# A change to a kernel

A Trainium2 kernel in raw Bass. Each change is traced through the code before it is run; then its result is given, and at the end why.

## The inputs

From the reference program:

~~~python
D_MODEL = 1024
BATCH = 1
SEQ = 1024
DEPTH = 1
DEC_BATCH = 8
DEC_SEQ = 1
PAST_LEN = 8192
PAGE_SIZE = 128
D_POOL = D_MODEL // 2
D_MLSTM = D_MODEL - D_POOL
POOL_WINDOWS = (2, 4, 8, 16)
POOL_GROUPS = len(POOL_WINDOWS)
POOL_GC = D_POOL // POOL_GROUPS
POOL_BUF = max(POOL_WINDOWS) - 1
NH = 4
DH = D_MLSTM // NH
MLSTM_CHUNK = 64
D_FF = 4 * D_MODEL
IN_DIM = D_POOL + 4 * D_MLSTM + 2 * NH
ALPHA = (2.0 * DEPTH) ** 0.25
BETA = (8.0 * DEPTH) ** -0.25
LN_EPS = 1e-5
kernel_name = "hymba_pool_mlstm_deepnorm_step"
_drawn_inputs = setup_inputs
def setup_inputs(seed: int = 0) -> dict:
    key = jax.random.key(seed)
    ks = jax.random.split(key, 24)
    nrm = jax.random.normal
    f32 = jnp.float32
    x_prompt = nrm(ks[0], (BATCH, SEQ, D_MODEL), f32)
    x_sample = nrm(ks[1], (DEC_BATCH, DEC_SEQ, D_MODEL), f32)
    state_pool = nrm(ks[2], (DEPTH, DEC_BATCH, POOL_BUF, D_POOL), f32)
    state_C = 0.5 * nrm(ks[3], (DEPTH, DEC_BATCH, NH, DH, DH), f32)
    state_n = 0.5 * nrm(ks[4], (DEPTH, DEC_BATCH, NH, DH), f32)
    state_m = nrm(ks[5], (DEPTH, DEC_BATCH, NH), f32)
    w_in = nrm(ks[6], (DEPTH, D_MODEL, IN_DIM), f32) * D_MODEL ** -0.5
    i_bias = 0.1 * nrm(ks[7], (DEPTH, NH), f32)
    f_bias = jnp.broadcast_to(jnp.linspace(3.0, 6.0, NH, dtype=f32), (DEPTH, NH)) + 0.1 * nrm(ks[8], (DEPTH, NH), f32)
    b_gate = jnp.concatenate([i_bias, f_bias], axis=-1)
    w_pool = nrm(ks[9], (DEPTH, POOL_GROUPS, POOL_GC, POOL_GC), f32) * POOL_GC ** -0.5
    pool_scale = 1.0 + 0.02 * nrm(ks[10], (DEPTH, D_POOL), f32)
    w_out = nrm(ks[11], (DEPTH, D_MODEL, D_MODEL), f32) * (D_MODEL ** -0.5) * BETA
    ln1_g = 1.0 + 0.02 * nrm(ks[12], (DEPTH, D_MODEL), f32)
    ln1_b = 0.02 * nrm(ks[13], (DEPTH, D_MODEL), f32)
    w_ff1 = nrm(ks[14], (DEPTH, D_MODEL, D_FF), f32) * D_MODEL ** -0.5
    b_ff1 = 0.02 * nrm(ks[15], (DEPTH, D_FF), f32)
    w_ff2 = nrm(ks[16], (DEPTH, D_FF, D_MODEL), f32) * (D_FF ** -0.5) * BETA
    b_ff2 = 0.02 * nrm(ks[17], (DEPTH, D_MODEL), f32)
    ln2_g = 1.0 + 0.02 * nrm(ks[18], (DEPTH, D_MODEL), f32)
    ln2_b = 0.02 * nrm(ks[19], (DEPTH, D_MODEL), f32)
    return {"x_prompt": x_prompt, "x_sample": x_sample,
            "state_pool": state_pool, "state_C": state_C, "state_n": state_n, "state_m": state_m,
            "w_in": w_in, "b_gate": b_gate, "w_pool": w_pool, "pool_scale": pool_scale,
            "w_out": w_out, "ln1_g": ln1_g, "ln1_b": ln1_b, "w_ff1": w_ff1, "b_ff1": b_ff1,
            "w_ff2": w_ff2, "b_ff2": b_ff2, "ln2_g": ln2_g, "ln2_b": ln2_b}
def setup_inputs(seed=0):
    import zlib
    import numpy as np
    out = dict(_drawn_inputs(seed))
    spreads = {}
    factors = {'pool_scale': 21.752,
     'ln1_g': 2.777,
     'b_ff1': 4.704,
     'b_ff2': 18.593,
     'ln2_g': 8.333,
     'ln2_b': 8.223,
     'ln1_b': 6.832}
    for name, (base, spread) in spreads.items():
        noise = np.random.default_rng([zlib.crc32(name.encode()), seed]).standard_normal(out[name].shape)
        drawn = base * np.exp(spread * noise) if base else spread * noise
        out[name] = jnp.asarray(drawn.astype(out[name].dtype))
    for name, factor in factors.items():
        out[name] = (out[name] * factor).astype(out[name].dtype)
    return out
~~~

## The kernel

This version passes the check below. Parts that the changes do not touch are left out, as marked.

~~~python
from contextlib import ExitStack
import concourse.bass as bass
from concourse import mybir
F32, F32R = mybir.dt.float32, mybir.dt.float32r
ACT = mybir.ActivationFunctionType
ALU = mybir.AluOpType
AX = mybir.AxisListType
P = 128
SEQ, NS = 1024, 8
D = 1024
KC = D // P
NT = SEQ + NS
NBLK = 3
BLK = NT // NBLK
NH, DH = 4, 128
WINDOWS = (2, 4, 8, 16)
NBUF = max(WINDOWS) - 1
# ... lines 18 to 21 left out
HALF = NT // 2
# ... lines 23 to 27 left out
UW = 256
ALPHA = 2.0 ** 0.25
EPS = 1e-5
TILES = [(BLK * b + P * j, min(P, BLK - P * j)) for b in range(NBLK) for j in range(3)]
PROJ = [("A", 0), ("B", 0), ("A", 1), ("B", 1), ("A", 2), ("B", 2), ("A", 3), ("B", 3), ("U", 1), ("U", 0)]
U_OUT = 1 + len(PROJ)
SU0, SU1 = 3, 9
NPP = 8
U_FFN = U_OUT + NBLK * (D // UW)
# ... lines 37 to 43 stand in the diff
    with ctx:
        base = (nc.sbuf_base + 63) // 64 * 64
        R = {}
        def at(name, shape, off, dt=F32):
            size = 4
            for s in shape[1:]:
                size *= s
            R[name] = off + size
            return nc.alloc_sbuf_tensor_at(name, shape, dt, offset=base + off)
        XROW = NT * 4
        o_xh, o_xl, o_r1 = 0, KC * XROW, 2 * KC * XROW
        o_r2 = 3 * KC * XROW
        o_raw = 4 * KC * XROW
# ... lines 57 to 59 left out
        XH = at("x_hi", [P, KC, NT], o_xh, F32R)
        XL = at("x_lo", [P, KC, NT], o_xl, F32R)
        Y = at("y_acc", [P, KC, NT], o_r1)
        RAW = at("w_raw", [P, 2, KC * UW], o_raw)
        WH = at("w_hi", [P, 2, KC * UW], o_wh, F32R)
        WL = at("w_lo", [P, 2, KC * UW], o_wl, F32R)
# ... lines 66 to 77 left out
        SH = [at(f"s_hi{q}", [P, 4, 4 * P], o_raw + SLOT * q + 14336, F32R) for q in range(2)]
# ... lines 79 to 88 left out
        SPN = at("state_pool_nat", [P, 4 * P], o_r2 + 3 * XROW + 16384)
        CN = at("const_nat", [P, P], o_r2 + 3 * XROW + 16384 + 2048)
        SPT = at("state_pool_T", [P, 4, NS, NBUF], o_r2 + 4096)
        row = lambda name, ch: at(name, [P, NT], o_r1 + ch * XROW)
        RC = row("gate_rows", 0)
        TI, TF, TBS = row("row_i", 1), row("row_f", 2), row("row_b", 3)
# ... lines 95 to 106 left out
        WSUM = put("win_state", [P, 4, NS])
# ... lines 108 to 126 left out
        CST = put("const_T", [P, 92])
# ... lines 128 to 130 left out
        o_ring = R["t4_place_b"] - 4 * P * 8
        WS = at("w_sum", [P, 2, KC * UW], o_wl)
        RL = at("w_raw_lo", [P, 2, KC * UW], o_raw, F32R)
        o_t3 = o_r2 + 6 * XROW
        def t_rows(name, rows, off):
            return at(name, [P, rows, BLK], off), at(name + "_r", [P, rows, BLK], off, F32R)
        TY, TYR = t_rows("t_rows", 12, o_r1)
        TR, TRR = t_rows("t_rows_b", 6, o_t3)
        TW, TWR = t_rows("t_rows_c", 3, R["win_a"] - 4 * (8 + NT))
        TB4, TB4R = t_rows("t_rows_d", 2, o_ring)
# ... lines 141 to 146 stand in the diff
        RP = at("state_qC", [P, P], R["probs"] - 1024)
        HC = at("h_blk", [P, 2, 4, BLK], o_fa + 4096)
        HT = at("h_unit", [P, 2, NT], o_fa)
        TMP = at("up_tmp", [P, 2, HALF], o_fa + 2 * XROW)
        TU = at("t_out", [P, 2, HALF], o_fa + 2 * XROW + 2 * HALF * 4)
# ... lines 152 to 163 left out
        two = [ctx.enter_context(nc.psum_tensor(f"bank{i}", [P, 2, 512], F32)) for i in range(4)]
        bank = [two[i // 2][:, i % 2, :] for i in range(8)]
        PA, PC, PD = [two[2], two[0]], two[3], two[1]
        B_, S_, T_, D_, N_ = bank[3:8]
        def sem(name):
            return ctx.enter_context(nc.semaphore(name))
        raw_in = [sem("raw_in0"), sem("raw_in1")]
        hi_done, lo_done = sem("hi_done"), sem("lo_done")
        gemm_done, gemm_read = sem("gemm_done"), sem("gemm_read")
        x_in = [sem(f"x_in{t}") for t in range(len(TILES))]
        small_in, bias_in, consts = sem("small_in"), sem("bias_in"), sem("consts")
        xT_ready, x_hi, x_lo = sem("xT_ready"), sem("x_hi_done"), sem("x_lo_done")
        stT_ready, stT_read = sem("stT_ready"), sem("stT_read")
        act_row, dve_row = sem("act_row"), sem("dve_row")
        colT, colT_read = sem("colT"), sem("colT_read")
        pool_step, smp_kept, wsum_ready = sem("pool_step"), sem("smp_kept"), sem("wsum_ready")
        s_ready, kvT_ready = sem("s_ready"), sem("kvT_ready")
        rows_out, bc_in = sem("rows_out"), [sem(f"bc_in{x}") for x in range(2)]
        dC_ready, num_ready = sem("dC_ready"), sem("num_ready")
        E_ready, Em_ready, v_ready = sem("E_ready"), sem("Em_ready"), sem("v_ready")
        hn_ready, P_ready, kw_ready, qi_ready = sem("hn_ready"), sem("P_ready"), sem("kw_ready"), sem("qi_ready")
        C_ready, den_ready, r_ready, y_ready = sem("C_ready"), sem("den_ready"), sem("r_ready"), sem("y_ready")
        ncol_ready, state_out = sem("ncol_ready"), sem("state_out")
# ... lines 187 to 193 stand in the diff
        kvs_T, kvs_read = sem("kvs_T"), sem("kvs_read")
        C_new, c_out = sem("C_new"), sem("c_out")
        pooled, mixed, mixed_read = sem("pooled"), sem("mixed"), sem("mixed_read")
        nat_T, nat_read, nat_out, outs = sem("nat_T"), sem("nat_read"), sem("nat_out"), sem("outs")
# ... lines 198 to 224 left out
        def wslot(t, s):
            return t[:, (s + 1) % 2, :].rearrange("p (k n) -> p k n", k=KC)
        def gslot(t):
            return t[:, 1, 0:KC * GATE_ROWS].rearrange("p (k n) -> p k n", k=KC)
# ... lines 229 to 290 left out
        def t_part(x, lo, k0, k1, raw=False):
# ... lines 292 to 310 left out
        def blk(b):
            return slice(BLK * b, BLK * (b + 1))
        w_in_v = a["w_in"][0].rearrange("(k p) n -> p k n", p=P)
# ... lines 314 to 316 left out
        hs_v = nc.dram_tensor("h_first", (FG // P, P, NT), F32, kind="Internal").ap().rearrange("c p n -> p c n")
        ops_v = nc.dram_tensor("h_ops", (NOP, NSU, P, HALF), F32, kind="Internal").ap().rearrange("x u p n -> x p u n")
        w2q_v = w2_v[:, 4:32, :].rearrange("p (u e) n -> p u e n", e=2)
        W2R, W2L, W2H = [DR[0], DR[5]], [DL[0], DL[5]], [DL[1], DL[3]]
        G1, B1, B2, PS, BF = 0, 8, 16, 24, 28
        n0T = CST[:, 60:92].rearrange("p (b h) -> p h b", h=NH)
        pr, sa = slice(0, SEQ), slice(SEQ, NT)
# ... lines 324 to 330 stand in the diff
        RAW_AT.append(raw_count[U_FFN % 2] + 16)
        def ffn_raw(i):
            return raw_count[(U_FFN + i) % 2] + 16 * (i // 2 + 1)
        def token_dma(eng, tile, dram_p, dram_s, t, to_sbuf, s):
# ... lines 335 to 346 left out
        def pair(p):
            h, j = p // PAIRS, p % PAIRS
            return h, j, slice(2 * P * j, 2 * P * (j + 1))
        def gap_pair(u, i):
# ... lines 351 to 357 stand in the diff
        L2_BANK = (6, 0, 6, 0, 6, 0, 6, 0, 4)
        LN2_EARLY = {9: 0, 11: 1, 13: 2, 17: 3, 19: 4, 21: 5}
        @block.sync
        def _(sp):
            for t in range(3):
                token_dma(sp, XNAT[0:TILES[t][1], t, :], a["x_prompt"], a["x_sample"], t, True, x_in[t])
            with nc.allow_non_contiguous_dma(reason="eight gate columns"):
                sp.dma_start(wslot(RAW, 0)[:, :, 0:2 * NH], w_in_v[:, :, 2560:2568]).then_inc(raw_in[0], 16)
            for t in range(3, len(TILES)):
                token_dma(sp, XNAT[0:TILES[t][1], t, :], a["x_prompt"], a["x_sample"], t, True, x_in[t])
# ... lines 368 to 376 left out
            def block1(t, x):
                return t[:, 0:4, blk(1)].bitcast(F32), b12_d[x]
            for u in range(1, U_OUT):
                kind, j = PROJ[u - 1]
                if u == SU0 - 1:
                    sp.wait_ge(x_lo, 2 * len(TILES))
                    for x, t in enumerate((XH, XL)):
                        sb, dr = block1(t, x)
                        sp.dma_start(dr, sb).then_inc(b12_out, 16)
                if by_seven(u - 2):
                    sp.wait_ge(gemm_done, outputs_to(u - 2))
                elif u >= 2:
                    sp.wait_ge(lo_done, u - 1)
                slot = wslot(RAW, u)
                if kind == "U":
                    sp.dma_start(slot, w_in_v[:, :, UW * j:UW * (j + 1)]).then_inc(raw_in[u % 2], 16)
# ... lines 393 to 399 stand in the diff
                    sp.wait_ge(b12_out, 48)
                    sp.wait_ge(ps_done, NPP * (SU1 - 1 - SU0) + 5)
                    for x, t in enumerate((XH, XL)):
                        sb, dr = block1(t, x)
                        sp.dma_start(sb, dr).then_inc(b12_in, 16)
            for u in range(U_OUT, U_FFN):
                j = (u - U_OUT) % (D // UW)
                sp.wait_ge(lo_done, u - 1)
                sp.dma_start(wslot(RAW, u), w_out_v[:, :, UW * j:UW * (j + 1)]).then_inc(raw_in[u % 2], 16)
            for i in range(NCL):
                s = U_FFN + i
                sp.wait_ge(lo_done, s - 1)
                sp.dma_start(wslot(RAW, s), w1_v[:, :, UW * i:UW * (i + 1)]).then_inc(raw_in[s % 2], 16)
# ... lines 413 to 443 left out
            sp.wait_ge(lo_done, U_FFN + 2)
            load_unit(0, 0)
            for b in range(NBLK):
                sp.wait_ge(sq_c, 4 * (b + 1))
                sp.dma_start(hs_v[:, 0:4, blk(b)], HC[:, b % 2, :, :]).then_inc(hc_out[b % 2], 16)
            sp.wait_ge(gemm_done, N_OUT + 12)
# ... lines 450 to 477 left out
            for t in range(1, NOP * len(GROUPS)):
# ... lines 479 to 500 left out
                elif i in (5, 6) and not more:
                    cs = slice(HALF * (i - 5), HALF * (i - 4))
# ... lines 503 to 505 left out
                    sp.dma_start(HR[:, :, cs], hs_v[:, :, cs]).then_inc(h_in[i - 5], 16)
# ... lines 507 to 521 left out
        def _(pool):
# ... lines 523 to 530 left out
            for name, n in (("ln1_g", 8), ("ln1_b", 8), ("b_ff2", 8), ("pool_scale", 4), ("b_ff1", 32)):
                pool.dma_start(CN[r:r + n, :], a[name][0].rearrange("(n p) -> n p", p=P)).then_inc(small_in, 16)
                r += n
            pool.dma_start(CN[r:r + 32, :], a["state_n"][0].rearrange("b h d -> (b h) d")).then_inc(small_in, 16)
# ... lines 535 to 538 left out
            pool.wait_ge(xT_ready, 2 * len(TILES) - 1)
            pool.dma_start(SPN[0:NS * NBUF, :], a["state_pool"][0].rearrange("b r c -> (b r) c")).then_inc(small_in, 16)
            pool.wait_ge(xT_ready, 2 * len(TILES))
# ... lines 542 to 545 left out
            pool.dma_start(a["pool_s"][0, :, 0:NBUF - 1, :], a["state_pool"][0, :, 1:NBUF, :]).then_inc(outs, 16)
            def keep(h, js):
                for j in js:
                    pool.wait_ge(gemm_read, N_GATE + 12 * h + (4, 6, 10)[j])
# ... lines 550 to 558 left out
            pool.wait_ge(dve_row, ROW_NEGM)
# ... lines 560 to 563 left out
            pool.wait_ge(dve_row, ROW_Z)
# ... lines 565 to 567 left out
            for h in range(NH):
# ... lines 569 to 586 left out
                if h == NH - 2:
                    pool.wait_ge(num_ready, PAIRS * (NH - 1))
                    pool.wait_ge(gemm_done, outputs_to(SU1 - 1))
                    pool.dma_start(WP[:, :, :], a["w_pool"][0].rearrange("g c d -> c g d")).then_inc(small_in, 16)
# ... lines 591 to 593 left out
            pool.dma_start(a["pool_p"][0, 0, :, :], UN[0:NBUF, :]).then_inc(nat_out, 16)
            pool.dma_start(a["pool_s"][0, :, NBUF - 1, :], UN[NBUF:NBUF + NS, :]).then_inc(nat_out, 16)
            pool.wait_ge(nat_read, 2)
            for h in range(NH):
                pool.dma_start(a["n_s"][0, :, h, :], NN[NS * h:NS * (h + 1), :]).then_inc(nat_out, 16)
# ... lines 599 to 631 left out
        def _(act):
            A = nc.scalar.activation
            def split_hi(u):
                act.wait_ge(raw_in[u % 2], RAW_AT[u])
                if u >= 2:
                    act.wait_ge(gemm_done, outputs_to(u - 2))
                if u == 0:
                    act.wait_ge(dve_row, ROW_PAD)
                    A(gslot(WH)[:, :, 0:NH], wslot(RAW, 0)[:, :, 0:NH], ACT.Copy)
                    A(gslot(WH)[:, :, 32:32 + NH], wslot(RAW, 0)[:, :, NH:2 * NH], ACT.Copy).then_inc(hi_done, 1)
                else:
                    A(WH[:, (u + 1) % 2, :], RAW[:, (u + 1) % 2, :], ACT.Copy).then_inc(hi_done, 1)
            act.wait_ge(consts, 2)
            A(SMALL[:, 3:4], ONES[:, 0:1], ACT.Copy)
            for s in range(2 * len(TILES)):
                t0, n = TILES[s // 2]
                act.wait_ge(xT_ready, s + 1)
                A(XH[:, 4 * (s % 2):4 * (s % 2) + 4, t0:t0 + n],
# ... lines 650 to 666 stand in the diff
                n = N_GATE + 6 * (u - 1) + i
                act.wait_ge(gemm_done, n + 1)
                src = bank[n % 3][:, 0:BLK]
                if kind == "U":
                    A(Y[:, UCH[u, f], blk(b)], src, ACT.Copy).then_inc(gemm_read, 1)
                elif kind == "A":
                    if j >= 2 and i == 0:
                        act.wait_ge(smp_kept, 3 * (j - 1))
                    A(QKV[j % 2][:, f, blk(b)], src, ACT.Copy, scale=(DH ** -0.5 if f else 1.0)).then_inc(gemm_read, 1)
                elif f == 0:
# ... lines 677 to 689 stand in the diff
            act.wait_ge(dve_row, ROW_Z)
            act.wait_ge(consts, 4)
            A(RC[32:32 + NH, :], TZ[0:NH, :], ACT.Exp).then_inc(act_row, 1)
            A(RC[96:96 + NH, :], TM[0:NH, :], ACT.Exp, scale=-1.0).then_inc(act_row, 1)
            act.wait_ge(dve_row, ROW_W)
# ... lines 695 to 714 left out
            def ps_hi_12(v):
                act.wait_ge(raw_in[v % 2], RAW_AT[v])
                act.wait_ge(gemm_done, outputs_to(v - 2))
                A(by_k(place(WH, v, 0, 2)), wslot(RAW, v)[:, :, 0:P], ACT.Copy).then_inc(ps_hi, 1)
            def ps_hi_34(v):
                act.wait_ge(ps_sum, at_su(v)(4, 2))
                A(place(WH, v, 2, 2), place(WS, v, 0, 2), ACT.Copy).then_inc(hi_done, 1)
# ... lines 722 to 726 left out
            def seven(u):
# ... lines 728 to 731 left out
                def copy(f, b, src, func=ACT.Copy):
                    A(ps_out(u, f, b), src[:, 0:BLK], func, scale=k_scale if f else 1.0).then_inc(gemm_read, 1)
# ... lines 734 to 746 left out
                A(place(WH, u, 0), place(WS, u, 3), ACT.Copy).then_inc(ps_hi, 1)
# ... lines 748 to 750 left out
                A(place(WH, u, 2), place(WS, u, 2), ACT.Copy).then_inc(ps_hi, 1)
# ... lines 752 to 754 left out
                A(by_k(place(WH, u, 3)), quarter(u, 2), ACT.Copy).then_inc(ps_hi, 1)
                act.wait_ge(gemm_done, n0 + 1)
                copy(0, 2, bank[3])
                A(by_k(place(WH, u, 1)), quarter(u, 3), ACT.Copy).then_inc(ps_hi, 1)
# ... lines 759 to 768 left out
                act.wait_ge(gemm_done, n0 + 6)
# ... lines 770 to 779 left out
            def t_hi_parts(i):
# ... lines 781 to 788 left out
                elif i == 5:
                    act.wait_ge(tx_sum, N_TSUM[1])
                    A(XH[:, 0:4, blk(1)], XLS[:, 0:4, blk(1)], ACT.Copy).then_inc(tx_hi, 1)
            for u in range(1, U_OUT):
# ... lines 793 to 800 left out
                for i in range(3 if u == 1 else 0, 6):
# ... lines 802 to 810 left out
                    if u == 9 and i == 2:
                        act.wait_ge(kvs_T, 1)
                        A(SN[0:32, :, :], B_[0:32, 0:384].rearrange("p (i n) -> p i n", i=3), ACT.Copy).then_inc(kvs_read, 1)
            def cat_hi_part(b, heads):
# ... lines 815 to 821 left out
                A(XH[:, ks, blk(b)], Y[:, ks, blk(b)], ACT.Copy).then_inc(cat_hi, 1)
            for i, g in enumerate((3, 2, 1, 0)):
                for b in range(NBLK):
                    act.wait_ge(mixed, 3 * i + b + 1)
                    A(Y[:, g, blk(b)], bank[b][:, 0:BLK], ACT.Copy, scale=CST[:, PS + g:PS + g + 1]).then_inc(mixed_read, 1)
# ... lines 827 to 829 left out
            def ffn_hi(i):
                s = U_FFN + i
                act.wait_ge(raw_in[s % 2], ffn_raw(i))
                act.wait_ge(gemm_done, outputs_to(s - 2))
                A(WH[:, (s + 1) % 2, :], RAW[:, (s + 1) % 2, :], ACT.Copy).then_inc(hi_done, 1)
            def mix_evac(u, f):
                b, j = (u - U_OUT) // 4, (u - U_OUT) % 4
                n = N_PROJ + 2 * (u - U_OUT) + f
                act.wait_ge(gemm_done, n + 1)
                if f == 0 and j == 0:
                    act.wait_ge(cat_lo, 2 * b + 2)
                A(Y[:, 2 * j + f, blk(b)], bank[n % 3][:, 0:BLK], ACT.Copy).then_inc(gemm_read, 1)
# ... lines 842 to 845 left out
            def x1_T(t):
                t0, n = TILES[t]
                act.wait_ge(nT_ready, t + 1)
                for f in range(KC):
                    A(Y[:, f, t0:t0 + n], (T_, D_)[f // 4][:, P * (f % 4):P * (f % 4) + n], ACT.Identity,
                      scale=CST[:, G1 + f:G1 + f + 1], bias=CST[:, B1 + f:B1 + f + 1]).then_inc(xv_ready, 1)
                act.wait_ge(xv_ready, KC * (t + 1))
                A(XH[:, :, t0:t0 + n], Y[:, :, t0:t0 + n], ACT.Copy).then_inc(x1_hi, 1)
            for u in range(U_OUT, U_FFN):
                b, j = (u - U_OUT) // 4, (u - U_OUT) % 4
                mix_evac(u, 0)
                if u == U_OUT:
                    act.wait_ge(nat_T, 1)
                    A(UN[0:NBUF + NS, :], B_[0:NBUF + NS, :], ACT.Copy).then_inc(nat_read, 1)
# ... lines 860 to 872 left out
            def hidden(i):
                n, c, b = N_OUT + i, i % 4, i // 4
                act.wait_ge(gemm_done, n + 1)
                if i == 8:
                    act.wait_ge(hc_out[0], 16)
                A(HC[:, b % 2, c, :], bank[n % 3][:, 0:BLK], ACT.Relu, bias=CST[:, BF + c:BF + c + 1]).then_inc(gemm_read, 1)
                act.wait_ge(gemm_read, n + 1)
# ... lines 880 to 886 left out
            def up_unit(j, r, last=False):
                n, m = at_unit(j, r), at_unit(j, r + 1)
                A(SMALL[:, 4 + 2 * r:6 + 2 * r], CST[:, bass.ds(j * 4 + (BF + 2 * NCL + 2 * r), 2)], ACT.Copy).then_inc(bf_ready, 1)
# ... lines 890 to 914 left out
                A(HT[:, 1, HALF:NT], HT[:, 1, HALF:NT], ACT.Relu, bias=SMALL[:, 5 + 2 * r:6 + 2 * r]).then_inc(relu_22, 1)
                act.wait_ge(relu_22, n(1, 1))
                A(HT[:, 1, HALF:NT], HT[:, 1, HALF:NT], ACT.Square).then_inc(sq_22, 1)
# ... lines 918 to 941 left out
            def h_hi_part(t):
# ... lines 943 to 945 left out
                A(h_slot(t, XH), h_slot(t, XLS), ACT.Copy).then_inc(dh_hi, 1)
# ... lines 947 to 971 left out
            A(XH[:, 0:4, HALF:NT], XLS[:, 0:4, HALF:NT], ACT.Copy).then_inc(t_hi, 1)
# ... lines 973 to 1005 left out
            for x in range(2):
                cs = slice(HALF * x, HALF * (x + 1))
                act.wait_ge(h_in[x], 16)
                A(HH[:, :, cs], HR[:, :, cs], ACT.Copy).then_inc(h_hi, 1)
# ... lines 1010 to 1021 left out
            def l2_scaled(t):
# ... lines 1023 to 1026 left out
                for half in range(2):
                    A(OUT[t % 3][0:n, 512 * half:512 * (half + 1)], bank[L2_BANK[t] + half][0:n, :], ACT.Copy,
# ... lines 1029 to 1035 left out
            l2_root(8)
        @block.vector
        def _(dve):
            V = nc.vector
            stt = V.scalar_tensor_tensor
# ... lines 1041 to 1049 stand in the diff
                    V.tensor_tensor(WL[:, q, :], RAW[:, q, :], WH[:, q, :].bitcast(F32), ALU.subtract).then_inc(lo_done, 1)
            row_n = [0]
            def row(ins, value=None):
                row_n[0] += 1
                ins.then_inc(dve_row, 1)
# ... lines 1055 to 1061 stand in the diff
                V.memset(INV[:, j:j + 1], 1.0 / (j + 1))
            row(V.memset(INV[:, NBUF - 1:NBUF], 1.0 / NBUF), ROW_INV)
            for s in range(2 * len(TILES)):
                t0, n = TILES[s // 2]
                ks = slice(4 * (s % 2), 4 * (s % 2) + 4)
                dve.wait_ge(x_hi, s + 1)
                V.tensor_tensor(XL[:, ks, t0:t0 + n],
                                bank[3 + s % 4][:, :].rearrange("p (k n) -> p k n", k=4)[:, :, 0:n],
# ... lines 1070 to 1079 stand in the diff
            row(stt(TF[0:NH, :], TF[0:NH, :], 0.0, TZ[0:NH, :], ALU.min, ALU.subtract))
            dve.wait_ge(consts, 5)
            dve.wait_ge(bias_in, 16 * 3)
            after_rows()
            V.tensor_tensor_scan(TBS[0:NH, pr], TN[0:NH, pr], TF[0:NH, pr], 0.0, ALU.mult, ALU.add)
            V.tensor_tensor_scan(TM[0:NH, pr], TF[0:NH, pr], TI[0:NH, pr], 0.0, ALU.add, ALU.max)
            row(V.tensor_tensor(SMALL[0:NH, 16:24], TF[0:NH, sa], SMALL[0:NH, 8:16], ALU.add))
            after_rows()
            row(V.tensor_tensor(TM[0:NH, sa], SMALL[0:NH, 16:24], TI[0:NH, sa], ALU.max))
            after_rows()
            V.tensor_copy(SMALL[0:NH, 40:49], TM[0:NH, SEQ - 1:NT])
            V.memset(SMALL[0:NH, 24:25], 0.0)
            row(V.tensor_copy(SMALL[0:NH, 25:32], chunks(TM)[:, 0:NCH - 1, P - 1]), ROW_M)
            row(V.tensor_tensor(TN[0:NH, pr], TBS[0:NH, pr], TM[0:NH, pr], ALU.subtract), ROW_NEGM)
            after_rows()
            V.tensor_tensor(chunks(TZ), chunks(TN), SMALL[0:NH, 24:32].rearrange("h (c o) -> h c o", o=1)
                            .to_broadcast([NH, NCH, P]), ALU.add)
            row(V.tensor_tensor(TZ[0:NH, sa], SMALL[0:NH, 16:24], TM[0:NH, sa], ALU.subtract), ROW_Z)
            row(V.tensor_tensor(RC[0:NH, pr], TI[0:NH, pr], TBS[0:NH, pr], ALU.subtract), ROW_A)
            after_rows()
# ... lines 1100 to 1105 stand in the diff
            for i, (g, src) in enumerate(((1, last_of_chunk), (1, of_samples), (2, of_samples), (3, of_samples))):
                onehot = IDN[:, 32 * g:32 * g + NH].rearrange("p (h o) -> p h o", o=1).to_broadcast([P, NH, NS])
                ins = V.tensor_tensor(ST[:, i, :, :], src.to_broadcast([P, NH, NS]), onehot, ALU.mult)
            row(ins, ROW_RX)
            def gate_columns():
# ... lines 1111 to 1117 left out
            def gate_h(p):
                h, j, cs = pair(p)
                dve.wait_ge(s_ready, p + 2)
                V.tensor_tensor(Y[:, 4 + h, cs], S_[:, 256:512], Y[:, 4 + h, cs], ALU.mult).then_inc(y_ready, 1)
            def att1(p):
                h, j, cs = pair(p)
# ... lines 1124 to 1168 left out
            def window(g, n_out):
                w = WINDOWS[g]
                u = Y[:, g, :]
                dve.wait_ge(gemm_read, n_out)
# ... lines 1173 to 1207 left out
            def ps_sums(v):
                n = at_su(v)
                dve.wait_ge(raw_in[v % 2], RAW_AT[v])
                dve.wait_ge(gemm_done, outputs_to(v - 2))
# ... lines 1212 to 1224 left out
            def ps_lo_34(v):
                dve.wait_ge(hi_done, v + 1)
                V.tensor_tensor(place(WL, v, 0, 2), place(WS, v, 0, 2), place(WH, v, 2, 2).bitcast(F32),
                                ALU.subtract).then_inc(lo_done, 1)
            def ps_lo_sum(u, c, x, hi):
                dve.wait_ge(ps_hi, at_su(u)(5, c))
                V.tensor_tensor(place(WL, u, x), place(WS, u, x), place(WH, u, hi).bitcast(F32), ALU.subtract).then_inc(ps_lo, 1)
            def ps_lo_raw(u, c, x, hi):
                dve.wait_ge(ps_hi, at_su(u)(5, c))
                lo = wslot(RL, u)[:, 4 * (x % 2):4 * (x % 2) + 4, P * (x // 2):P * (x // 2 + 1)]
                V.tensor_tensor(lo, quarter(u, x), by_k(place(WH, u, hi)).bitcast(F32), ALU.subtract).then_inc(ps_lo, 1)
            def ps_add(u, c, f, b, product, copied, src):
                kind, j = PROJ[u - 1]
                dve.wait_ge(ps_done, at_su(u)(NPP, product))
                dve.wait_ge(gemm_read, N_GATE + 6 * (u - 1) + copied)
# ... lines 1240 to 1243 left out
                stt(y, src[:, 0:BLK], DH ** -0.5 if kind == "A" and f else 1.0, y, ALU.mult, ALU.add).then_inc(ps_added, 1)
# ... lines 1245 to 1278 left out
            def t_sums(i):
# ... lines 1280 to 1300 left out
                elif i == 4:
                    dve.wait_ge(gemm_done, N_GATE + 6 * (SU0 - 2) + 4)
# ... lines 1303 to 1307 left out
                elif i == 5:
# ... lines 1309 to 1313 left out
                    V.tensor_tensor(XL[:, 0:4, blk(1)], XLS[:, 0:4, blk(1)], x_at(0, 0, 1), ALU.subtract).then_inc(tx_lo, 1)
            for u in range(1, U_OUT):
                if u > 1 and prep_gap(u) is None:
                    split_lo(u + 1)
                if u == 2:
# ... lines 1319 to 1321 left out
                    dve.wait_ge(wsum_ready, 4)
# ... lines 1323 to 1328 left out
                if u == 9:
# ... lines 1330 to 1334 left out
                    dve.wait_ge(gemm_done, outputs_to(SU1 - 1))
# ... lines 1336 to 1404 left out
            def ln1_a(t):
# ... lines 1406 to 1410 left out
                for half in range(2):
                    cs = slice(512 * half, 512 * (half + 1))
# ... lines 1413 to 1481 left out
            def up_unit(j, r, last=False):
# ... lines 1483 to 1507 left out
                V.tensor_tensor(halves(HT[:, 0, HALF:NT]), halves(TMP[:, 1, :]), pair_sum(PD), ALU.add).then_inc(up_added, 1)
# ... lines 1509 to 1566 left out
            def h_lo_part(t):
                dve.wait_ge(dh_hi, t + 1)
                V.tensor_tensor(h_slot(t, XL), h_slot(t, XLS), h_slot(t, XH).bitcast(F32), ALU.subtract).then_inc(dh_lo, 1)
# ... lines 1570 to 1620 left out
            def last_h_lo(x):
                cs = slice(HALF * x, HALF * (x + 1))
                dve.wait_ge(h_hi, x + 1)
                V.tensor_tensor(HL[:, :, cs], HR[:, :, cs], HH[:, :, cs].bitcast(F32), ALU.subtract).then_inc(h_lo, 1)
            def add_down(m):
# ... lines 1626 to 1633 left out
                stt(y, z, CST[:, B2 + o:B2 + o + 1], y, ALU.add, ALU.add).then_inc(down_read, 1)
# ... lines 1635 to 1664 left out
            dve.wait_ge(xv_ready, KC * len(TILES))
# ... lines 1666 to 1676 left out
            dve.wait_ge(gemm_done, N_OUT + 12)
            V.tensor_tensor(XLS[:, 0:4, HALF:NT], x12, x11, ALU.subtract).then_inc(t_sum, 1)
# ... lines 1679 to 1758 left out
        def _(pe):
            def mm(out, lhsT, rhs, start=True, stop=True):
                return nc.tensor.matmul(out, lhsT, rhs, start=start, stop=stop, skip_group_check=True)
            def tr(out, in_):
                n = in_.shape[0]
                return nc.tensor.transpose(out, in_, IDN[0:n, 0:n])
            def split_product(out, w_hi, w_lo, x_hi_, x_lo_, ks, before=None):
                for i, k in enumerate(ks):
                    if before:
                        before(k)
                    mm(out, w_hi(k), x_hi_(k), i == 0, False)
                    mm(out, w_hi(k), x_lo_(k), False, False)
                    last = mm(out, w_lo(k), x_hi_(k), False, i == len(ks) - 1)
                return last
            def x_tiles(t0, t1):
                for s in range(2 * t0, 2 * t1):
                    t, half = s // 2, s % 2
                    n = TILES[t][1]
                    if half == 0:
                        pe.wait_ge(x_in[t], 32 if t == len(TILES) - 1 else 16)
                    if s >= 4:
                        pe.wait_ge(x_lo, s - 3)
                    for k in range(4):
                        last = tr(bank[3 + s % 4][:, P * k:P * k + n],
                                  XNAT[0:n, t, P * (4 * half + k):P * (4 * half + k + 1)])
# ... lines 1784 to 1791 stand in the diff
                    mm(N_[:, 0:P], IDN[:, :], IDN[:, :])
            keep_busy(8)
            for t in range(5):
                x_tiles(t, t + 1)
# ... lines 1796 to 1810 stand in the diff
                return split_product(bank[n % 3][:, 0:BLK], lambda k: wslot(WH, u)[:, k, cs], lambda k: wslot(WL, u)[:, k, cs],
                                     lambda k: XH[:, k, blk(b)], lambda k: XL[:, k, blk(b)], ks, before)
            def att1(p):
                if p:
# ... lines 1815 to 1818 left out
                    for i in range(2):
                        last = tr(S_[:, 256 + P * i:256 + P * (i + 1)], HN[:, i, :])
# ... lines 1821 to 1824 left out
                h, j, cs = pair(p)
# ... lines 1826 to 1859 left out
            def seven(u):
                n, n0 = at_su(u), N_GATE + 6 * (u - 1)
                first = u == SU0
                hi = lambda x: lambda k: place(WH, u, x)[:, P * k:P * (k + 1)]
# ... lines 1864 to 1879 left out
                if first:
                    pe.wait_ge(gemm_read, n0 - 1)
                product(1, hi(1), raw_lo(1), x_of(1, 0), True, True).then_inc(ps_done, 1)
                pe.wait_ge(gemm_read, n0 - 1)
                product(0, hi(0), raw_lo(0), x_of(0, 0), True, False).then_inc(ps_done, 1)
# ... lines 1885 to 1887 left out
                pe.wait_ge(gemm_read, n0)
                product(3, hi(0), raw_lo(0), x_of(0, 2), True, False).then_inc(ps_done, 1)
                pe.wait_ge(lo_done, u + 1)
                pe.wait_ge(gemm_read, n0 + 1)
                if first:
                    pe.wait_ge(tx_lo, T_LO0 + 2)
                product(0, hi(2), sum_lo(0), t_of(2), False, False).then_inc(ps_done, 1)
                part(1)
                if first:
                    pe.wait_ge(tx_lo, T_LO0 + N_THI[1] - T_HI0)
                product(2, hi(3), sum_lo(1), x_of(0, 1), True, False).then_inc(ps_done, 1)
                product(3, hi(1), raw_lo(1), x_of(1, 2), False, True).then_inc(gemm_done, 1)
                part(2)
                pe.wait_ge(ps_lo, n(5, 2))
                pe.wait_ge(gemm_read, n0 + 2)
                product(0, hi(0), sum_lo(3), t_of(3), False, False).then_inc(ps_done, 1)
                pe.wait_ge(ps_lo, n(5, 3))
                pe.wait_ge(gemm_read, n0 + 3)
                product(2, hi(2), sum_lo(2), x_of(1, 1), False, True).then_inc(ps_done, 1)
                part(3)
                pe.wait_ge(ps_lo, n(5, 4))
                pe.wait_ge(gemm_read, n0 + 4)
                product(3, hi(3), raw_lo(2), x_of(0, 2), True, False)
                pe.wait_ge(ps_lo, n(5, 5))
                pe.wait_ge(ps_added, n(3, 2))
                product(0, hi(1), raw_lo(3), t_of(4), False, True).then_inc(ps_done, 1)
                part(4)
                product(3, hi(1), raw_lo(3), x_of(1, 2), False, True).then_inc(gemm_done, 5)
                part(5)
            for u in range(1, U_OUT):
                if u == 3:
                    pe.wait_ge(colT_read, 3)
                    pe.wait_ge(consts, 3)
# ... lines 1921 to 1929 stand in the diff
                            pe.wait_ge(gemm_read, n - 1)
                            pe.wait_ge(ps_added, 3 * (SU1 - SU0))
# ... lines 1932 to 1937 stand in the diff
                        for x in range(2):
                            for c in range(4):
                                last = tr((T_, D_)[x][:, P * c:P * (c + 1)], RC[:, P * (4 * x + c):P * (4 * x + c + 1)])
                            last.then_inc(colT, 1)
                        mm(N_[:, 0:P], ONES[:, :], ST[:, 0:4, :, :].rearrange("p a h b -> p (a h b)")).then_inc(colT, 1)
# ... lines 1943 to 1945 left out
                    if u == 9 and i == 1:
                        pe.wait_ge(smp_n, 1)
                        for x, rows in enumerate((ST[:, 2, :, :], SM[:, 1, :, :], ST[:, 8, :, :])):
                            last = tr(B_[0:32, P * x:P * (x + 1)], rows.rearrange("p x y -> p (x y)"))
                        last.then_inc(kvs_T, 1)
            pe.wait_ge(small_in, 16 * 8)
            for i, g in enumerate((3, 2, 1, 0)):
                pe.wait_ge(pooled, i + 1)
                for b in range(NBLK):
                    if i == 0:
                        pe.wait_ge(gemm_read, N_PROJ - 2 + b)
                    else:
                        pe.wait_ge(mixed_read, 3 * (i - 1) + b + 1)
                    mm(bank[b][:, 0:BLK], WP[:, g, :], Y[:, g, blk(b)]).then_inc(mixed, 1)
                if i == 0:
                    att1(NPAIR)
            def mix_T(t):
                t0, n = TILES[t]
                pe.wait_ge(gemm_read, N_PROJ + KC * (t // 3 + 1))
# ... lines 1965 to 1971 left out
            def norm_T(t):
                t0, n = TILES[t]
                pe.wait_ge(ln_norm, t + 1)
                if t:
                    pe.wait_ge(xv_ready, KC * t)
# ... lines 1977 to 1979 left out
            for u in range(U_OUT, U_FFN):
                b, j = (u - U_OUT) // 4, (u - U_OUT) % 4
                pe.wait_ge(lo_done, u + 1)
# ... lines 1983 to 1985 left out
                for f in range(2):
# ... lines 1987 to 1989 left out
                    unit_product(u, f, b, n, (4, 5, 6, 7, 0, 1, 2, 3),
                                 operands if j == f == 0 else None).then_inc(gemm_done, 1)
                    if b == 0:
                        if u == U_OUT and f == 0:
# ... lines 1994 to 1998 left out
                            tr(D_[0:36, 0:P], NO[:, :]).then_inc(nat_T, 1)
                    else:
                        t = 3 * (b - 1) + j
                        if (b, j, f) == (1, 0, 1):
                            pe.wait_ge(qC_ready, 4)
                            mm(N_[:, 264:296], RP[:, :], ROWSEL[:, :, :].rearrange("p b h -> p (b h)")).then_inc(kvs_T, 1)
# ... lines 2005 to 2009 left out
            def classical(i):
                b, s, f = i // 4, U_FFN + i % 4 // 2, i % 2
                n, cs = N_OUT + i, slice(P * f, P * (f + 1))
                if i in (0, 2):
                    pe.wait_ge(lo_done, s + 1)
                if i % 4 == 0:
                    pe.wait_ge(x1_lo, 3 * (b + 1))
                pe.wait_ge(gemm_read, n - 2)
                split_product(bank[n % 3][:, 0:BLK], lambda k: wslot(WH, s)[:, k, cs], lambda k: wslot(WL, s)[:, k, cs],
                              lambda k: XH[:, k, blk(b)], lambda k: XL[:, k, blk(b)], range(KC)).then_inc(gemm_done, 1)
# ... lines 2020 to 2030 left out
            def up_unit(j, r, first=False):
                n = at_unit(j, r)
                hi = lambda x: lambda k: SH[r][:, x, P * k:P * (k + 1)]
# ... lines 2034 to 2047 left out
                if first and r == 0:
                    pe.wait_ge(gemm_read, N_OUT + 12)
# ... lines 2050 to 2064 left out
            def down_op(t):
# ... lines 2066 to 2069 left out
                for m in range(4):
                    cs = slice(P * m, P * (m + 1))
# ... lines 2072 to 2087 left out
            def down_step(after):
                for m in range(24):
                    b, p, o = m // 8, m % 8 // 4, m % 4
                    cs = slice(P * o, P * (o + 1))
# ... lines 2092 to 2100 left out
                    split_product(bank[3 + (m + 1) % 3][:, 0:BLK], lambda k: W2H[p][:, k, cs], lambda k: W2L[p][:, k, cs],
                                  lambda k: HH[:, k, blk(b)], lambda k: HL[:, k, blk(b)], range(FG // P)).then_inc(down_done, 1)
# ... lines 2103 to 2106 left out
            def sum_T(t):
                t0, n = TILES[t]
                pe.wait_ge(down_read, 3 + KC * (t // 3 + 1))
# ... lines 2110 to 2149 left out
~~~

## The check

Each version is built for the chip and then run in the instruction-level simulator with its race detector on. The run must end, and the outputs must be finite and agree with the reference within bounds. A version can fail by a data race, a semaphore race, a deadlock, NaN or inf, wrong values, a read of memory that it has not written, or a refusal by the build. The simulator fills memory that was never written with NaN and refuses most reads of bytes that still belong to an earlier tile.

## Change 1, to the kernel above

~~~diff
--- before.py
+++ after.py
@@ -37,7 +37,7 @@
 N_GATE = NBLK
 N_PROJ = N_GATE + 6 * len(PROJ)
 N_OUT = N_PROJ + NBLK * KC
-GATE_ROWS = 36
+GATE_ROWS = 100
 PAIRS = NCH // 2
 def build_layer(nc, a):
     ctx = ExitStack()
@@ -141,6 +141,7 @@
         TP, TPR = t_rows("t_row_e", 1, R["w_pool_sb"] - 4 * 4 * P)
         T_HI = {2: [(TYR, 0, 4, 0)], 3: [(TYR, 8, 4, 0)], 4: [(TRR, 4, 2, 0), (TB4R, 0, 2, 2)]}
         T_LO = {2: [(TYR, TY, 4, 4, 0)], 3: [(TRR, TR, 0, 4, 0)], 4: [(TWR, TW, 0, 3, 0), (TPR, TP, 0, 1, 3)]}
+        GL = at("gate_low", [P, 2, NT], R["rows_bc"] - 8192)
         SN = at("sample_rows_nat", [P, 3, P], o_ring)
         VS = at("state_v", [P, P], R["decay"] - 1024)
         QKS = at("state_qk", [P, 2, 32], R["decay"] - 512)
@@ -187,7 +188,7 @@
         ps_sum, ps_hi, ps_lo = sem("ps_sum"), sem("ps_hi"), sem("ps_lo")
         ps_done, ps_added = sem("ps_done"), sem("ps_added")
         tx_sum, tx_hi, tx_lo, b12_out, b12_in = dve_row, act_row, wsum_ready, x_in[0], x_in[1]
-        T_SUM0, T_HI0, T_LO0 = 11, 6, 4
+        T_SUM0, T_HI0, T_LO0 = 13, 6, 4
         c_in, prod_ready = sem("c_in"), sem("prod_ready")
         sn_out, qk_in, vs_in, qC_ready = sem("sn_out"), sem("qk_in"), sem("vs_in"), sem("qC_ready")
         smp, smp_y, smp_n = sem("smp_step"), sem("smp_y"), sem("smp_n")
@@ -324,7 +325,7 @@
         raw_count = [0, 0]
         RAW_AT = []
         for u in range(U_FFN):
-            raw_count[u % 2] += 32 if 1 <= u <= 8 else 16
+            raw_count[u % 2] += 32 if 2 <= u <= 8 else 16
             RAW_AT.append(raw_count[u % 2])
         def outputs_to(u):
             return N_GATE + 6 * u if u < U_OUT else N_PROJ + 2 * (u - U_OUT + 1)
@@ -351,7 +352,7 @@
             gap = 6 * (u - 3) + i
             return (gap % 3, gap // 3) if gap >= 0 else (None, None)
         UCH = {(9, 0): 3, (9, 1): 2, (10, 0): 1, (10, 1): 0}
-        ROW_PAD, ROW_INV, ROW_M, ROW_NEGM, ROW_Z, ROW_A, ROW_W, ROW_RX = 1, 2, 6, 7, 8, 9, 10, 11
+        ROW_PAD, ROW_INV, ROW_GATES, ROW_M, ROW_NEGM, ROW_Z, ROW_A, ROW_W, ROW_RX = 1, 2, 4, 8, 9, 10, 11, 12, 13
         NPAIR = NH * PAIRS
         CAT_PARTS = {(0, 0): (1, True), (0, 1): (1, False), (0, 2): (2, False), (1, 0): (2, True)}
         LN1_LAST = {1: ((0, 7),), 2: ((1, 6),), 3: ((0, 8),), 4: ((1, 7),), 5: ((1, 8),)}
@@ -393,7 +394,8 @@
                 else:
                     for s in range(2):
                         c = 512 + 512 * s + DH * j + (1024 if kind == "B" else 0)
-                        sp.dma_start(slot[:, :, P * s:P * (s + 1)], w_in_v[:, :, c:c + P]).then_inc(raw_in[u % 2], 16)
+                        sp.dma_start(slot[:, :, P * s:P * (s + 1)], w_in_v[:, :, c:c + P])\
+                            .then_inc(x_in[2] if (u, s) == (1, 0) else raw_in[u % 2], 16)
                 if u >= 3:
                     load_rows(u - 3)
                 if u == SU1:
@@ -650,17 +652,26 @@
                   bank[3 + s % 4][:, :].rearrange("p (k n) -> p k n", k=4)[:, :, 0:n], ACT.Copy).then_inc(x_hi, 1)
                 if s == 5:
                     split_hi(0)
-            split_hi(1)
+            def first_unit_hi(f):
+                act.wait_ge((x_in[2], raw_in[1])[f], (32, RAW_AT[1])[f])
+                A(wslot(WH, 1)[:, :, P * f:P * (f + 1)], wslot(RAW, 1)[:, :, P * f:P * (f + 1)], ACT.Copy)\
+                    .then_inc((x_hi, hi_done)[f], 1)
+            first_unit_hi(0)
             act.wait_ge(bias_in, 16 * 3)
             for b in range(NBLK):
                 act.wait_ge(gemm_done, b + 1)
+                A(GL[0:NH, 0, blk(b)], bank[b][64:64 + NH, 0:BLK], ACT.Copy)
+                A(GL[0:NH, 1, blk(b)], bank[b][96:96 + NH, 0:BLK], ACT.Copy)
                 A(TI[0:NH, blk(b)], bank[b][0:NH, 0:BLK], ACT.Identity, bias=SMALL[0:NH, 0:1])
                 A(TF[0:NH, blk(b)], bank[b][32:32 + NH, 0:BLK], ACT.Identity, bias=SMALL[0:NH, 1:2]).then_inc(gemm_read, 1)
-            act.wait_ge(stT_ready, 1)
-            A(CST[:, :], B_[:, 0:92], ACT.Copy).then_inc(stT_read, 1)
-            act.wait_ge(stT_ready, 2)
-            A(SPT[:, :, :, :].rearrange("p g b r -> p g (b r)"),
-              S_[:, :].rearrange("p (g n) -> p g n", g=4)[:, :, 0:NS * NBUF], ACT.Copy).then_inc(stT_read, 1)
+                if b == 1:
+                    first_unit_hi(1)
+            def constants():
+                act.wait_ge(stT_ready, 1)
+                A(CST[:, :], B_[:, 0:92], ACT.Copy).then_inc(stT_read, 1)
+                act.wait_ge(stT_ready, 2)
+                A(SPT[:, :, :, :].rearrange("p g b r -> p g (b r)"),
+                  S_[:, :].rearrange("p (g n) -> p g n", g=4)[:, :, 0:NS * NBUF], ACT.Copy).then_inc(stT_read, 1)
             def evac(u, i):
                 kind, j = PROJ[u - 1]
                 f, b = i // 3, chain_block(u, i)
@@ -677,13 +688,14 @@
                     A(QKV[j % 2][:, 2, blk(b)], src, ACT.Copy).then_inc(gemm_read, 1)
                 else:
                     A(Y[:, 4 + j, blk(b)], src, ACT.Sigmoid).then_inc(gemm_read, 1)
-            act.wait_ge(gemm_read, NBLK)
+            act.wait_ge(dve_row, ROW_GATES)
             A(TZ[0:NH, :], TF[0:NH, :], ACT.Abs).then_inc(act_row, 1)
             act.wait_ge(act_row, 1)
             A(TM[0:NH, :], TZ[0:NH, :], ACT.Exp, scale=-1.0).then_inc(act_row, 1)
             act.wait_ge(act_row, 2)
             A(TZ[0:NH, :], TM[0:NH, :], ACT.Ln, bias=1.0).then_inc(act_row, 1)
             evac(1, 0)
+            constants()
             evac(1, 1)
             split_hi(2)
             evac(1, 2)
@@ -1041,9 +1053,9 @@
             def split_lo(u):
                 dve.wait_ge(hi_done, u + 1)
                 if u == 0:
-                    raw, hi, lo = wslot(RAW, 0), gslot(WH).bitcast(F32), gslot(WL)
-                    V.tensor_tensor(lo[:, :, 0:NH], raw[:, :, 0:NH], hi[:, :, 0:NH], ALU.subtract)
-                    V.tensor_tensor(lo[:, :, 32:32 + NH], raw[:, :, NH:2 * NH], hi[:, :, 32:32 + NH],
+                    raw, hi, lo = wslot(RAW, 0), gslot(WH).bitcast(F32), gslot(WH)
+                    V.tensor_tensor(lo[:, :, 64:64 + NH], raw[:, :, 0:NH], hi[:, :, 0:NH], ALU.subtract)
+                    V.tensor_tensor(lo[:, :, 96:96 + NH], raw[:, :, NH:2 * NH], hi[:, :, 32:32 + NH],
                                     ALU.subtract).then_inc(lo_done, 1)
                 else:
                     q = (u + 1) % 2
@@ -1055,7 +1067,6 @@
                 assert value in (None, row_n[0]), (value, row_n[0])
             def after_rows():
                 dve.wait_ge(dve_row, row_n[0])
-            V.memset(WL[:, 1, 0:KC * GATE_ROWS].bitcast(F32), 0.0)
             row(V.memset(WH[:, 1, 0:KC * GATE_ROWS].bitcast(F32), 0.0), ROW_PAD)
             after_rows()
             for j in range(NBUF - 1):
@@ -1070,10 +1081,16 @@
                                 XH[:, ks, t0:t0 + n].bitcast(F32), ALU.subtract).then_inc(x_lo, 1)
                 if s == 5:
                     split_lo(0)
-            split_lo(1)
-            dve.wait_ge(stT_read, 2)
-            for g, w in enumerate(WINDOWS):
-                V.tensor_reduce(WSUM[:, g, :], SPT[:, g, :, NBUF - (w - 1):NBUF], AX.X, ALU.add).then_inc(wsum_ready, 1)
+            def first_unit_lo(f):
+                dve.wait_ge((x_hi, hi_done)[f], (2 * len(TILES) + 1, 2)[f])
+                cs = slice(P * f, P * (f + 1))
+                V.tensor_tensor(wslot(WL, 1)[:, :, cs], wslot(RAW, 1)[:, :, cs], wslot(WH, 1)[:, :, cs].bitcast(F32),
+                                ALU.subtract).then_inc((x_lo, lo_done)[f], 1)
+            first_unit_lo(0)
+            first_unit_lo(1)
+            dve.wait_ge(gemm_read, NBLK)
+            row(V.tensor_tensor(TF[0:NH, :], TF[0:NH, :], GL[0:NH, 1, :], ALU.add))
+            row(V.tensor_tensor(TI[0:NH, :], TI[0:NH, :], GL[0:NH, 0, :], ALU.add), ROW_GATES)
             def chunks(t):
                 return t[0:NH, pr].rearrange("h (c t) -> h c t", t=P)
             dve.wait_ge(act_row, 3)
@@ -1100,6 +1117,9 @@
             V.tensor_tensor(chunks(TBS), chunks(RC), chunks(TN)[:, :, P - 1:P].to_broadcast([NH, NCH, P]), ALU.add)
             row(V.tensor_tensor(TBS[0:NH, sa], TI[0:NH, sa], TM[0:NH, sa], ALU.subtract), ROW_W)
             split_lo(2)
+            dve.wait_ge(stT_read, 2)
+            for g, w in enumerate(WINDOWS):
+                V.tensor_reduce(WSUM[:, g, :], SPT[:, g, :, NBUF - (w - 1):NBUF], AX.X, ALU.add).then_inc(wsum_ready, 1)
             dve.wait_ge(act_row, 6)
             last_of_chunk = RC[:, pr].rearrange("p (o c t) -> p o c t", o=1, t=P)[:, :, :, P - 1]
             of_samples = RC[:, sa].rearrange("p (o c) -> p o c", o=1)
@@ -1784,8 +1804,10 @@
                     last.then_inc(xT_ready, 1)
             def gates(b):
                 pe.wait_ge(x_lo, 6 * b + 6)
-                split_product(bank[b][0:GATE_ROWS, 0:BLK], lambda k: gslot(WH)[:, k, :], lambda k: gslot(WL)[:, k, :],
-                              lambda k: XH[:, k, blk(b)], lambda k: XL[:, k, blk(b)], range(KC)).then_inc(gemm_done, 1)
+                for k in range(KC):
+                    mm(bank[b][0:GATE_ROWS, 0:BLK], gslot(WH)[:, k, :], XH[:, k, blk(b)], k == 0, False)
+                    last = mm(bank[b][0:GATE_ROWS, 0:BLK], gslot(WH)[:, k, :], XL[:, k, blk(b)], False, k == KC - 1)
+                last.then_inc(gemm_done, 1)
             pe.wait_ge(consts, 1)
             def keep_busy(n):
                 for _ in range(n):
@@ -1796,15 +1818,16 @@
                 keep_busy(2 if t < 4 else 0)
             pe.wait_ge(lo_done, 1)
             gates(0)
-            x_tiles(5, 9)
+            x_tiles(5, 7)
             gates(1)
+            x_tiles(7, 9)
             gates(2)
-            pe.wait_ge(small_in, 16 * 7)
-            pe.wait_ge(x_lo, 2 * len(TILES))
-            tr(B_[:, 0:92], CN[0:92, :]).then_inc(stT_ready, 1)
-            for g in range(4):
-                last = tr(S_[:, P * g:P * g + NS * NBUF], SPN[0:NS * NBUF, P * g:P * (g + 1)])
-            last.then_inc(stT_ready, 1)
+            def constants():
+                pe.wait_ge(small_in, 16 * 7)
+                tr(B_[:, 0:92], CN[0:92, :]).then_inc(stT_ready, 1)
+                for g in range(4):
+                    last = tr(S_[:, P * g:P * g + NS * NBUF], SPN[0:NS * NBUF, P * g:P * (g + 1)])
+                last.then_inc(stT_ready, 1)
             def unit_product(u, f, b, n, ks=range(KC), before=None):
                 pe.wait_ge(gemm_read, n - 2)
                 cs = slice(P * f, P * (f + 1))
@@ -1921,9 +1944,14 @@
                 if by_seven(u):
                     seven(u)
                     continue
-                pe.wait_ge(lo_done, u + 1)
+                if u == 1:
+                    pe.wait_ge(x_lo, 2 * len(TILES) + 1)
+                else:
+                    pe.wait_ge(lo_done, u + 1)
                 for i in range(6):
                     n = N_GATE + 6 * (u - 1) + i
+                    if (u, i) == (1, 3):
+                        pe.wait_ge(lo_done, 2)
                     f = UCH[u, i // 3] % 2 if u >= 9 else i // 3
                     if u == SU1:
                         if i == 0:
@@ -1932,6 +1960,8 @@
                         elif i == 1:
                             pe.wait_ge(b12_in, 48)
                     unit_product(u, f, chain_block(u, i), n).then_inc(gemm_done, 1)
+                    if u == 1 and i == 0:
+                        constants()
                     if u == 2 and i == 1:
                         pe.wait_ge(dve_row, ROW_RX)
                         pe.wait_ge(stT_read, 2)
~~~

### Trace

1. Hunks in order.
 - `GATE_ROWS` goes from 36 to 100: gate slots of `WH` and output rows of banks 0 to 2.
 - `GL`, [P, 2, NT] F32, sits at `R["rows_bc"] - 8192`.
 - `T_SUM0` becomes 13. `raw_count` gives unit 1 only 16. The row numbers shift and `ROW_GATES` = 4 appears.
 - SP: the first half of unit 1 now increments `x_in[2]`.
 - ACT: unit 1 is split in halves, `GL` copies are added, `constants()` moves after `evac(1, 0)`, and the Abs waits on `ROW_GATES`.
 - DVE: the gate residual goes into `WH`, unit 1 is split in halves, two adds appear, and the `WSUM` reductions move behind `split_lo(2)`.
 - PE: gates take 16 matmuls per block, tiles 7 and 8 follow `gates(1)`, constants follow product (1, 0), and `lo_done` 2 is awaited at (1, 3).

2. Do 100 rows fit the gate slot? `gslot` takes 8 * 100 = 800 of 2048 elements, and the memset covers the same 800. Raw columns 0:4 and 4:8 give high parts in rows 0:4 and 32:36, residuals in rows 64:68 and 96:100. Products hi·xh and hi·xl land in rows 0 and 32, lo·xh and lo·xl in rows 64 and 96. The sum is complete. ACT reads PSUM at partitions 64 and 96, and output of 344 columns fits one bank.

3. Is `WH` slot 1 ordered? ACT waits `ROW_PAD`, DVE waits `hi_done` 1, PE waits `lo_done` 1. `split_hi(2)` overwrites it only after `gemm_done` reaches `outputs_to(0)` = 3. That order holds. No printed reader uses the removed `WL` memset.

4. Row counts: PAD 1, INV 2, adds 3 and 4, min 5, sample sum 6, TM 7, M 8, NEGM 9, Z 10, A 11, W 12, RX 13. Every assertion matches, and `T_SUM0` = 13 agrees.

5. Gate adds: DVE waits `gemm_read` 3, incremented on ACT behind all `GL`, TI and TF writes. ACT then waits `dve_row` 4, and DVE waits `act_row` 3 before reading TF again. Both operands start at partition 0. `GL` takes 8256 bytes from an offset 8192 before the end of `rows_bc`, so it runs 64 bytes past. What lies there is left out; no claim follows.

6. Could the new waits lock? ACT `first_unit_hi(0)` needs `x_in[2]` 32, from two DMAs. It gives `x_hi` 19; DVE gives `x_lo` 19; PE starts unit 1. `first_unit_hi(1)` needs `gemm_done` 2 and `raw_in[1]` 16, gives `hi_done` 2, then `lo_done` 2 serves (1, 3). Product (1, 0) has n = 3 and needs `gemm_read` 1. `constants()` on ACT follows `evac(1, 0)`, and PE has issued the transposes right after that product. DVE waits `stT_read` 2 after `split_lo(2)`, whose `hi_done` 3 comes after ACT's constants. There is no cycle.

7. Banks 3 and 4 for the constants: the removed `x_lo` 18 wait is covered by `x_lo` 19 ahead of unit 1. Tiles 5 and 6 give s up to 13, so `gates(1)` at `x_lo` 12 can be met.

8. Who may meet the waits on `x_in[2]`? SP issues the token DMA of tile 2 with `x_in[2]` += 16. Later, at u = 1, s = 0, it issues `.then_inc(x_in[2] if (u, s) == (1, 0) ...)`, another 16. The printed waits in that loop are `x_lo` at u = 2 and `lo_done` at u >= 2; at u = 1 there is none. PE waits `pe.wait_ge(x_in[t], 32 if t == len(TILES) - 1 else 16)`, so 16 for t = 2.
 Each DMA raises its semaphore by up to 16 separate engine increments, and the Trainium skill page "DMA: Bandwidth & Descriptors" states that completion is not FIFO per issuing engine and that two DMAs in flight on one semaphore can fill each other's count.
 With 10 from tile 2 and 6 from the weights, PE passes at 16 and transposes an XNAT tile partly unlanded. Does something hold SP until PE has passed? Lines 368 to 376 are left out and could hold a wait; none is printed. The older reuses differ: `b12_out` on `x_in[0]` comes behind `sp.wait_ge(x_lo, 2 * len(TILES))`, which proves the old waits passed. The new reuse has no such line.

9. The total of 32 on ACT is sound in itself, since both DMAs must finish. `raw_in[1]` for unit 1 is 16, and unit 3 adds to it only after `lo_done` 2, which follows ACT's wait. That semaphore is clean.

10. Does the moved `WSUM` read still have its bytes? SPT lies at `o_r2 + 4096`, 1920 bytes. The placement of QKV is left out, though `o_t3 = o_r2 + 6 * XROW` suggests six QKV rows before it. If so, and if `QKV[0]` is the first of the two buffers, its row 1 starts at 4128, inside SPT, and `evac(1, 3)` writes it. Before, the reductions preceded `ROW_Z`, for which ACT waits. Now they follow `ROW_W` and `split_lo(2)`, and no printed wait on ACT covers them. This would be a possible data race, resting on an unseen address.

11. Ranking: the `x_in[2]` reuse rests on printed lines and is met first, at PE's third token tile, long before the SPT read. An unseen SP wait would be needed to close it. The SPT overlap is second. The forecast is a semaphore race on `x_in[2]`, where the wait for 16 can be met by increments of the weight DMA.

Verdict before the run: it fails with a semaphore race (chance of passing: 17 in 100).

### Result

The version failed with a semaphore race.

~~~text
SemaphoreRace: PE (I-4287) waits for semaphore $108 x_in2 >= 16, which can be met by SP (I-176) (incremented it to 16) and also by SP (I-185) (incremented it to 32): on hardware the wait may pass after either.
~~~

## Trying a fix

Step 8 found it: PE's wait for `x_in2` >= 16 can be met by I-176's token load or I-185's weight load. The weight load must follow the token increments, so SP waits for 16 first. Step 10's possible SPT overlap gets an ACT wait on `wsum_ready`.

~~~diff
--- before.py
+++ after.py
@@ -395,4 +395,6 @@
                     for s in range(2):
                         c = 512 + 512 * s + DH * j + (1024 if kind == "B" else 0)
+                        if (u, s) == (1, 0):
+                            sp.wait_ge(x_in[2], 16)
                         sp.dma_start(slot[:, :, P * s:P * (s + 1)], w_in_v[:, :, c:c + P])\
                             .then_inc(x_in[2] if (u, s) == (1, 0) else raw_in[u % 2], 16)
@@ -682,4 +684,6 @@
                     A(Y[:, UCH[u, f], blk(b)], src, ACT.Copy).then_inc(gemm_read, 1)
                 elif kind == "A":
+                    if (u, i) == (1, 3):
+                        act.wait_ge(wsum_ready, 4)
                     if j >= 2 and i == 0:
                         act.wait_ge(smp_kept, 3 * (j - 1))
~~~

The weight increments now follow all 16 token increments, which PE's wait counts, so they cannot stand in for them; ACT's total of 32 stays. The token load was issued earlier, so SP cannot lock there. `wsum_ready` reaches 4 after `hi_done` 3 and `stT_read` 2, both given before `evac(1, 3)`. The 64 bytes of `GL` past `rows_bc` and other left-out placements remain the main risk. Chance of passing: 72 in 100.

The patched version passed the check.

The run confirms the two hunks together; the patched version was not run on a chip. The SP wait cures the fault. It gives up only the overlap of unit 1's weight loads, and of what SP issues later, with the landing of token tile 2. The `wsum_ready` wait rests on a guess at the left-out placement of `QKV` and may be more order than needed: no run tested it alone. That I-176 and I-185 are those two loads is likely from SP's order, not stated by the message.

## Why change 1 failed

The deciding rule comes from the message and the DMA skill page: two DMAs in flight on one semaphore can fill each other's count. Before the change, only the tile load incremented `x_in[2]` in the printed code, and both weight halves went to `raw_in[1]`. By that page a chip could be harmed, since PE could transpose `XNAT` rows that have not landed.

The trace in hindsight. Step 8 decided it, and its contrast with `b12_out` holds. Its list of waits in SP's loop is incomplete: `gemm_done` replaces `lo_done` where `by_seven(u - 2)` holds, and `b12_out` and `ps_done` are awaited at `SU1`. None of these acts at u = 1, so its conclusion stands.

Step 8 left open whether lines left out held SP back; the message shows that nothing ordered the two loads safely.

Step 5 left open the 64 bytes past `rows_bc`. The patched version keeps the `GL` placement and ran clean, so it is not a fault that the check finds. Step 10 guessed at the placement of `QKV` over `SPT`. The patched version adds a wait on ACT there, so its pass does not show whether the moved `WSUM` reads needed one.

To carry over. When an SP DMA is given a semaphore that an earlier SP DMA already uses, and all waits on it are `wait_ge`, it is enough that its issuing queue first waits either for something that proves every lower wait on that semaphore has passed, or for the full count that those waits need. A final wait for the full total does not protect the earlier wait for 16.
